# A change to a kernel

A Trainium2 kernel in Tile. Each change is traced through the code before it is run; then its result is given, and at the end why.

## The inputs

From the reference program:

~~~python
D_MODEL = 1024
BATCH = 1
SEQ = 1024
DEPTH = 2
GRID_W = 64
CTX_LEN = 256
N_MIXERS = 2
N_RWKV = (DEPTH + 1) // 2
N_ATTN = DEPTH // 2
RWKV_HEAD = 64
RWKV_HEADS = D_MODEL // RWKV_HEAD
DECAY_LORA = 64
AAA_LORA = 64
GATE_LORA = 128
GN_EPS = 64e-5
ATTN_HEAD = 64
ATTN_HEADS = D_MODEL // ATTN_HEAD
KV_HEADS = 4
KV_GROUP = ATTN_HEADS // KV_HEADS
Q_BLOCK = 128
ROPE_THETA = 10000.0
D_FF = 4 * D_MODEL
NORM_EPS = 1e-6
kernel_name = "hybrid_rwkv7_gqa_dit_block"
_drawn_inputs = setup_inputs
def setup_inputs(seed: int = 0) -> dict:
    key = jax.random.key(seed)
    ks = iter(jax.random.split(key, 48))
    D = D_MODEL
    nrm = lambda shape, std: jax.random.normal(next(ks), shape, jnp.float32) * std
    uni = lambda shape, lo, hi: jax.random.uniform(next(ks), shape, jnp.float32, lo, hi)
    qkv_w = (ATTN_HEADS + 2 * KV_HEADS) * ATTN_HEAD
    return {
        "x": nrm((BATCH, SEQ, D), 1.0),
        "c": nrm((BATCH, D), 1.0),
        "ctx": nrm((BATCH, CTX_LEN, D), 1.0),
        "c_ctx": nrm((D,), 1.0),
        "w_mod": nrm((DEPTH, D, 6 * D), 0.5 * D ** -0.5),
        "b_mod": nrm((DEPTH, 6 * D), 0.01),
        "norm_mix": 1.0 + nrm((DEPTH, D), 0.05),
        "norm_mlp": 1.0 + nrm((DEPTH, D), 0.05),
        "mlp_w1": nrm((DEPTH, D, D_FF), D ** -0.5),
        "mlp_w2": nrm((DEPTH, D_FF, D), D_FF ** -0.5),
        "rwkv_mu": uni((N_RWKV, 6, D), 0.0, 1.0),
        "rwkv_wr": nrm((N_RWKV, D, D), D ** -0.5),
        "rwkv_wk": nrm((N_RWKV, D, D), D ** -0.5),
        "rwkv_wv": nrm((N_RWKV, D, D), D ** -0.5),
        "rwkv_wo": nrm((N_RWKV, D, D), D ** -0.5),
        "rwkv_w0": uni((N_RWKV, 2, D), -4.0, 1.0),
        "rwkv_w1": nrm((N_RWKV, 2, D, DECAY_LORA), D ** -0.5),
        "rwkv_w2": nrm((N_RWKV, 2, DECAY_LORA, D), 0.5 * DECAY_LORA ** -0.5),
        "rwkv_a0": nrm((N_RWKV, 2, D), 0.1),
        "rwkv_a1": nrm((N_RWKV, 2, D, AAA_LORA), D ** -0.5),
        "rwkv_a2": nrm((N_RWKV, 2, AAA_LORA, D), 0.5 * AAA_LORA ** -0.5),
        "rwkv_g1": nrm((N_RWKV, D, GATE_LORA), D ** -0.5),
        "rwkv_g2": nrm((N_RWKV, GATE_LORA, D), GATE_LORA ** -0.5),
        "rwkv_k_k": 0.85 + nrm((N_RWKV, D), 0.05),
        "rwkv_k_a": 1.0 + nrm((N_RWKV, D), 0.05),
        "rwkv_r_k": nrm((N_RWKV, RWKV_HEADS, RWKV_HEAD), 0.1),
        "rwkv_ln_w": 1.0 + nrm((N_RWKV, D), 0.05),
        "rwkv_ln_b": nrm((N_RWKV, D), 0.01),
        "attn_wqkv": nrm((N_ATTN, D, qkv_w), D ** -0.5),
        "attn_q_norm": 1.0 + nrm((N_ATTN, ATTN_HEAD), 0.05),
        "attn_k_norm": 1.0 + nrm((N_ATTN, ATTN_HEAD), 0.05),
        "attn_wo": nrm((N_ATTN, ATTN_HEADS * ATTN_HEAD, D), (ATTN_HEADS * ATTN_HEAD) ** -0.5),
        "final_norm": 1.0 + nrm((D,), 0.05),
    }
def setup_inputs(seed=0):
    import zlib
    import numpy as np
    out = dict(_drawn_inputs(seed))
    spreads = {}
    factors = {'ctx': 2.69,
     'norm_mix': 3.235,
     'rwkv_w1': 5.583,
     'rwkv_w2': 5.604,
     'rwkv_a0': 7.787,
     'rwkv_k_k': 200.0,
     'rwkv_k_a': 4.688,
     'rwkv_ln_w': 34.191,
     'rwkv_ln_b': 200.0,
     'attn_q_norm': 48.557,
     'attn_k_norm': 40.773,
     'norm_mlp': 8.0}
    for name, (base, spread) in spreads.items():
        noise = np.random.default_rng([zlib.crc32(name.encode()), seed]).standard_normal(out[name].shape)
        drawn = base * np.exp(spread * noise) if base else spread * noise
        out[name] = __import__('jax').numpy.asarray(drawn.astype(out[name].dtype))
    for name, factor in factors.items():
        out[name] = (out[name] * factor).astype(out[name].dtype)
    return out
~~~

## The kernel

This version passes the check below. Parts that the changes do not touch are left out, as marked.

~~~python
import collections
import itertools
from contextlib import ExitStack
import numpy as np
import concourse.bass as bass
import concourse.tile as tile
from concourse import mybir
F32 = mybir.dt.float32
F32R = mybir.dt.float32r
AF = mybir.ActivationFunctionType
ALU = mybir.AluOpType
AX = mybir.AxisListType
PSUM = bass.MemoryType.PSUM
DRAM = bass.MemoryType.DRAM
D = 1024
KT = 8
NL = 1024
NX = 256
NT = NL + NX
FF = 4096
H = 64
TB = [(0, 512), (512, 512), (1024, 256)]
PB = 256
NC = PB // 32
# ... lines 25 to 32 left out
def layout(i):
# ... lines 34 to 59 left out
    ln = np.asarray(i["rwkv_ln_w"])[0].reshape(4, 2, 2, H)
# ... lines 61 to 100 left out
class K:
    def __init__(self, tc, I, O, ctx, dbg):
        self.tc, self.nc, self.I, self.O, self.ctx, self.dbg = tc, tc.nc, I, O, ctx, dbg
        self.const = ctx.enter_context(tc.tile_pool(name="const", reuse_waits="tile", bufs=1))
        self.dram = ctx.enter_context(tc.tile_pool(name="dram", reuse_waits="tile", bufs=1, space=DRAM))
        self.c, self.S, self.tables = {}, {}, None
# ... lines 107 to 118 left out
    def order(self, late, early):
        self.tc.add_manual_dep(late.ins, early.ins.name, mybir.DependencyInfo(mybir.DependencyClass.NoSync, mybir.DependencyReason.DATA), reason="order")
# ... lines 121 to 151 left out
def mod_part(k, l, c, pool, psum, tag, halves=None):
    nc, W, M = k.nc, 512, 4
    ps = psum.tile([128, 512], F32, name="ps_mod", tag=tag)
    for half in range(2):
        if halves:
            ws = [halves.tile([128, NT], F32, name="wmod", tag=t)[:, :2 * W].rearrange("p (k w) -> p k w", k=2) for t in ("hid_h", "hid_l")]
        else:
            ws = [pool.tile([128, 4, W], F32, name="wmod", tag="wmod")]
# ... lines 160 to 162 left out
        for _ in range(4):
# ... lines 164 to 168 left out
    ps = psum.tile([128, 512], F32, name="ps_mod", tag=tag)
# ... lines 170 to 174 left out
def drain(*gens):
    for g in gens:
        for _ in g:
            pass
def weave(main, n, *tracks):
    state = [[0, *t, *(0, n)[len(t) - 2:]] for t in tracks]
    for i, _ in enumerate(main):
        for t in state:
            while i >= t[3] and t[0] < t[1] * (i + 1 - t[3]) / (t[4] - t[3]):
                t[0] += 1
                next(t[2], None)
    drain(*(t[2] for t in state))
def _chain(gens):
    for g in gens:
        yield from g
# ... lines 190 to 199 left out
    nc.scalar.activation(y, y, AF.Exp, scale=-0.5)
# ... lines 201 to 204 left out
def load_w(k, pools, src, n, eng="gpsimd"):
# ... lines 206 to 217 left out
        ps = psum.tile([128, 512], F32, name="ps_pj", tag=tag)
# ... lines 219 to 229 left out
def project_wide(k, ws, xs, psum, blocks, tag="pj"):
    nc = k.nc
    out = [[(t0, n, psum.tile([128, 512], F32, name="ps_pj", tag=tag)) for t0, n in blocks] for _ in ws]
    for kt in range(KT):
        xh, xl = xs[kt]
        sl = slice(kt * 128, kt * 128 + 128)
        for (hi, lo), parts in zip(ws, out):
# ... lines 237 to 240 left out
def mix(k, h, ct, j, out, t0=0, n=NT, pool=False):
# ... lines 242 to 245 left out
    else:
        nc.scalar.activation(out[:, :n], h[:, t0:t0 + n], AF.Copy, scale=om)
    e = min(t0 + n, NL)
    if t0 < NL:
        rows = lambda a, b: a[:, b:b + e - t0].rearrange("p (r c) -> p r c", c=64)
        kind = ct // 2
        if kind == 0:
            o, i = rows(out, 0)[:, :, 1:], rows(h, t0)[:, :, :63]
        elif kind == 1:
            o, i = rows(out, 0)[:, :, :63], rows(h, t0)[:, :, 1:]
# ... lines 256 to 258 left out
        else:
            b = min(e, NL - 64)
            o, i = out[:, 0:b - t0], h[:, t0 + 64:b + 64]
        nc.vector.scalar_tensor_tensor(o, i, mu, o, ALU.mult, ALU.add)
    if t0 + n > NL:
        if ct < 4:
            o, i = out[:, NL + 1 - t0:NT - t0], h[:, NL:NT - 1]
        else:
            o, i = out[:, NL - t0:NT - 1 - t0], h[:, NL + 1:NT]
        nc.vector.scalar_tensor_tensor(o, i, mu, o, ALU.mult, ALU.add)
class Norm:
# ... lines 270 to 283 left out
    def rstd(self, psum, tag):
        k, nc, e = self.k, self.k.nc, self.blocks[-1][0] + self.blocks[-1][1]
        m, y, t = (self.col[:, j, :e // 128] for j in range(3))
        ps = psum.tile([128, 512], F32, name="ps_n", tag=tag)
# ... lines 288 to 290 left out
        for t0, n in self.blocks:
# ... lines 292 to 295 left out
            nc.scalar.copy(self.acc[:, t0:t0 + n], ps[:, :n])
    def apply(self, ct, x, t0, n, gain, shift, out):
        nc, s = self.k.nc, 0 if t0 < NL else 1
        nc.vector.tensor_tensor(out, x[:, t0:t0 + n], self.acc[:, t0:t0 + n], ALU.mult)
        nc.gpsimd.tensor_scalar(out, out, gain[:, ct, s:s + 1], shift[:, ct, s:s + 1], ALU.mult, ALU.add)
    def apply_split(self, x, gain, shift, xs):
        nc = self.k.nc
        for ct, (hi, lo) in enumerate(xs):
            for b, (t0, n) in enumerate(self.blocks):
                s, sl = int(t0 >= NL), slice(t0, t0 + n)
# ... lines 306 to 309 left out
def rwkv_consts(k):
    k.ctile("PT", [128, KT, 2, 41], pool=k.rc)
    k.ctile("zr", [128, KT, NT // 128, 2], pool=k.rc)
    dt = lambda n, shape: k.dram.tile(shape, F32, name="d_" + n, tag="d_" + n)
    S = k.S
    S["lg1"] = dt("lg1", [128, NT])
    S["h"] = [dt(f"h{ct}", [128, NT]) for ct in range(KT)]
# ... lines 317 to 328 stand in the diff
    k.nc.vector.tensor_tensor(rkb, rk, k.c["bones"][:, 0:128:64].unsqueeze(1).to_broadcast([128, KT, 2]), ALU.mult)
def lora1(k, h, j, nm, xw, wp, pw):
    nc = k.nc
    wl = wp.tile([128, KT, 128], F32, name="wl", tag="wl", bufs=1)
    nc.sync.dma_start(out=wl, in_=k.I[nm])
    for t0, n in TB:
        ps = pw.tile([128, 512], F32, name="ps_lo", tag="pw")
# ... lines 336 to 347 left out
        for hid, own, oth in ((f, slice(0, 64), slice(64, 128)), (b, slice(64, 128), slice(0, 64))):
            nc.scalar.copy(hid[own], t[own, :n])
# ... lines 350 to 352 left out
def phase_a(k, hs, ps, ls, pg):
    tc, nc, S = k.tc, k.nc, k.S
    hp = hs.enter_context(tc.tile_pool(name="hp", reuse_waits="tile", bufs=1, side="right"))
    h = [hp.tile([128, NT], F32, name=f"h{ct}", tag=f"h{ct}") for ct in range(KT)]
    pt = ps.enter_context(tc.tile_pool(name="pt", reuse_waits="tile", bufs=1, space=PSUM))
    with ExitStack() as e2:
        xp = e2.enter_context(tc.tile_pool(name="xp", reuse_waits="tile", bufs=1))
        wp = e2.enter_context(tc.tile_pool(name="wmp", reuse_waits="tile", bufs=2))
        sp = e2.enter_context(tc.tile_pool(name="sqp", reuse_waits="tile", bufs=3))
        x = []
        for ct in range(KT):
            t = xp.tile([128, NT], F32, name=f"x{ct}", tag=f"x{ct}")
            nc.sync.dma_start(out=t, in_=k.I["xt"][ct])
            x.append(t)
        nm = Norm(k, xp, (sp, "n_sq"), TB)
        for ct in range(KT):
            nm.add(ct, x[ct])
        drain(*(mod_part(k, 0, c, wp, pt, "pt") for c in range(4)))
        g0 = mod_gain(k, 0, 1, "norm_mix0", "g_mix0")
        pn = e2.enter_context(tc.tile_pool(name="pn", reuse_waits="tile", bufs=3, space=PSUM))
# ... lines 373 to 379 left out
    pp = ps.enter_context(tc.tile_pool(name="pp", reuse_waits="tile", bufs=4, space=PSUM))
    xw = hs.enter_context(tc.tile_pool(name="xw", reuse_waits="tile", bufs=5, side="right"))
    xh = ls.enter_context(tc.tile_pool(name="xh", reuse_waits="tile", bufs=8))
    w1 = ls.enter_context(tc.tile_pool(name="w1", reuse_waits="tile", bufs=2))
    w2 = ls.enter_context(tc.tile_pool(name="w2", reuse_waits="tile", bufs=3))
    ev = ls.enter_context(tc.tile_pool(name="ev", reuse_waits="tile", bufs=2))
    def mixed(h, kt, j, xw, pool=False):
        a = xh.tile([128, NT], F32R, name="xhi", tag="xhi")
        l = xh.tile([128, NT], F32R, name="xlo", tag="xlo")
        for t0, n in TB:
            t = xw.tile([128, 512], F32, name="xj", tag="xj")
            mix(k, h, kt, j, t, t0, n, pool)
            nc.scalar.copy(a[:, t0:t0 + n], t[:, :n])
# ... lines 393 to 396 left out
    def outputs(nm, wn, xs, kp=None):
        for ct in range(KT):
            wts = [load_w(k, (w1, w2), k.I[wn][ct][:, a * 4:a * 4 + 4].rearrange("p k m -> p (k m)"), 512) for a in range(2)]
            e = []
            for part in project(k, wts, xs, pp, TB[2:] + TB[:2] if nm == "v" else TB, KT, fine=True):
                yield
                if part is None:
                    continue
                t0, n, ps = part
                t = kp.tile([128, 512], F32, name="pj_k", tag="pj_k", bufs=4) if kp else ev.tile([128, 512], F32, name="pj_sb", tag="pj_sb")
                nc.scalar.copy(t[:, :n], ps[:, :n])
                if nm == "v":
                    v_tokens(k, t, ct, t0, n, ev, pt)
                    if t0 == NL:
                        v_rows(k, ct, 32, 40)
                    elif t0 + n == NL:
# ... lines 413 to 416 left out
            if kp:
                kk_norm(k, e, ct, kp, pt)
    def late():
        xs = []
        with tc.tile_pool(name="xw2", reuse_waits="tile", bufs=2) as xw2:
# ... lines 422 to 428 left out
    wm = hs.enter_context(tc.tile_pool(name="wm", reuse_waits="tile", bufs=1, side="right"))
    mods = _chain([mod_part(k, l, c, wm, pg, "g") for l, c in [(0, c) for c in range(4, 12)] + [(1, c) for c in range(4)]])
    lora = lambda j, nm: lora1(k, h, j, nm, xw, xw, k.pw)
    with tc.tile_pool(name="kkp", reuse_waits="tile", bufs=1) as kp:
# ... lines 433 to 439 left out
        ps = pt.tile([128, 512], F32, name="ps_kk", tag="pt")
        nc.tensor.matmul(ps[:, :n], k.c["bones"], sq[:, t0:t0 + n], start=True, stop=True)
        nc.scalar.activation(sq[:, t0:t0 + n], ps[:, :n], AF.Ln, bias=k.c["eps"][:, 1:2])
    nc.scalar.activation(sq, sq, AF.Exp, scale=-0.5)
# ... lines 444 to 452 left out
    ps = pt.tile([128, 4, 128], F32, name="ps_vt", tag="pt")
# ... lines 454 to 463 left out
def first_chunk(d, blk):
    return 0 if blk == 4 else NC + (3 - blk if d else blk) * NC
class Prep:
    def __init__(self, k, wk, ip, pw, pg):
        nc = k.nc
        self.k, self.wk, self.ip, self.pw, self.pg, self.inv = k, wk, ip, pw, pg, iter(())
        for n in ("smask", "gmask"):
            k.cload(n, pool=wk)
    def weights(self, ct):
        k, nc, wk = self.k, self.k.nc, self.wk
        raw = wk.tile([128, 2, 2, 128], F32, name="l2raw", tag="KB", bufs=2)
        nc.sync.dma_start(out=raw, in_=k.I["lo2"][:, :, :, ct * 128:ct * 128 + 128])
        hi = wk.tile([128, 2, 2, 128], F32R, name="l2hi", tag="l2hi")
        lo = wk.tile([128, 2, 2, 128], F32R, name="l2lo", tag="l2lo")
        nc.scalar.copy(hi, raw)
        nc.gpsimd.tensor_tensor(lo, raw, hi.bitcast(F32), ALU.subtract)
        return hi, lo
    def fetch(self, U, ct, blk, u0, d, B):
        B["in"] = self.wk.tile([128, 3, PB], F32, name="ld", tag="ld", bufs=3)
        self.k.nc.sync.dma_start(out=B["in"], in_=self.k.S["in"][ct][:, :, blk * PB:blk * PB + PB])
    def half(self, U, ct, blk, u0, d, B):
        k, nc, S, wk = self.k, self.k.nc, self.k.S, self.wk
        t0, n0 = blk * PB, first_chunk(d, blk)
        at = slice(None) if d == 0 else slice(NC - 1, None, -1)
        ch = lambda a: a.rearrange("p (c t) -> p c t", t=CL)
        pr, ct2 = divmod(ct, 2)
        if d == 0:
            if U["ct"] != ct:
                U["wts"], U["ct"] = self.weights(ct), ct
            B["wts"], B["kd"] = U["wts"], []
        yield
        wts, (rt, kt, kn) = B["wts"], (B["in"][:, j] for j in range(3))
        ps = self.pw.tile([128, 2, PB], F32, name="ps_l2", tag="pw")
        for i in range(2):
            for j in range(2):
                mm = nc.tensor.matmul(ps[:, i, :], wts[j][:, i, d, :], k.c[f"hid_{('lw1', 'la1')[i]}{d}"][:, t0:t0 + PB],
# ... lines 500 to 502 left out
        s = wk.tile([128, NC, 33], F32, name="sgw", tag="sgw", bufs=2)
        nc.gpsimd.memset(s[:, :, 0:1], 0.0)
        nc.scalar.activation(s[:, :, 1:33], ps[:, 0].rearrange("p (c t) -> p c t", t=CL), AF.Tanh, bias=k.c["hw0"][:, d, ct:ct + 1], scale=0.5)
        a = wk.tile([128, PB], F32, name="av", tag="av", bufs=2)
        nc.scalar.activation(a, ps[:, 1], AF.Tanh, bias=k.c["ha0"][:, d, ct:ct + 1], scale=0.5)
        yield
        nc.scalar.activation(s[:, :, 1:33], s[:, :, 1:33], AF.Identity, bias=k.c["eps"][:, 3:4], scale=0.5)
        kd = wk.tile([128, PB], F32, name="kd", tag="kd", bufs=4)
        B["kd"].append(kd)
        nc.scalar.activation(kd, a, AF.Identity, bias=k.c["omhka"][:, 0, ct:ct + 1], scale=k.c["hka"][:, 0, ct:ct + 1])
# ... lines 513 to 518 left out
        PX = wk.tile([128, NC, 33], F32, name="PX", tag="PX", bufs=2)
        nc.scalar.activation(PX, s, AF.Exp, scale=DECAY_C)
        PM = s
        nc.scalar.activation(PM, s, AF.Exp, scale=-DECAY_C)
        yield
        nc.scalar.copy(k.c["PT"][:, ct, d, n0 + 1 - d:n0 + 1 - d + NC], PM[:, at, 32])
        KB = wk.tile([128, NC, 2, CL], F32, name="KB", tag="KB", bufs=2)
        AR = wk.tile([128, NC, 64], F32, name="AR", tag="AR", bufs=2)
# ... lines 527 to 530 left out
        nc.vector.scalar_tensor_tensor(KB[:, at, 1 - ct2], ch(a), -0.5, pi, ALU.mult, ALU.mult)
        yield
        nc.vector.tensor_tensor(AR[:, at, 32:64], ch(rt), pq, ALU.mult)
        nc.vector.tensor_tensor(KB[:, at, ct2], ch(kd), pi, ALU.mult)
        yield
        G = wk.tile([128, NC, 64], F32, name="G", tag=f"G{d}")
        KT_ = wk.tile([128, NC // 2, 2, 32, 2], F32, name="KT", tag=f"KT{d}")
        for c in range(2):
            nc.vector.transpose(KT_[:, :, :, :, c], KB[:, c::2])
        mask = k.c["gmask"].rearrange("p (a b e) -> p a b e", a=2, b=2)[:, ct2, d].unsqueeze(1).to_broadcast([128, NC, 64])
        if "Lr" not in U:
            U["Lr"] = [wk.tile([128, 32, 32], F32, name=f"Lr{e}", tag=f"Lr{e}") for e in range(2)]
        gk = self.pg.tile([128, NC, 64], F32, name="ps_g", tag="g")
        for c in range(NC):
            for h in range(2):
                rows, anti = slice(h * 64, h * 64 + 64), slice(64 - h * 64, 128 - h * 64)
                mm = nc.tensor.matmul(gk[anti, c, :], KB[rows, c].rearrange("p b t -> p (b t)"), AR[rows, c, :], start=True, stop=True,
                                 tile_position=(h * 64, 64 - h * 64))
            if c == NC // 2 - 1:
# ... lines 550 to 554 left out
        for h in range(2):
            q = QUAD[ct2, h] * 32
            nc.scalar.copy(U["Lr"][d][q:q + 32, u0:u0 + NC, :], gk[q:q + 32, :, 0:32])
        yield
        yield
        for t, anti in ((AR, 0), (G, 1)):
            for half in range(2):
                nc.sync.dma_start(out=own_rows(S["ST"], pr, ct2 * 2 + d, n0, half, anti), in_=t[half * 64:half * 64 + 64].rearrange("p (i c) e -> p i (c e)", c=2))
# ... lines 563 to 569 stand in the diff
            nc.gpsimd.tensor_tensor(zs, B["kd"][0], B["kd"][1], ALU.add)
            nc.gpsimd.tensor_tensor(zs, rt, zs, ALU.mult)
            ps = self.pw.tile([128, 2, 2], F32, name="ps_z", tag="pw")
            for b in range(2):
                nc.tensor.matmul(ps[:, b, :], zs[:, b * 128:b * 128 + 128], k.c["rkb"][:, ct], start=True, stop=True)
            nc.scalar.copy(k.c["zr"][:, ct, blk * 2:blk * 2 + 2, :], ps)
        yield
    def invert(self, Lr, dst, engs):
        k, nc, ip = self.k, self.k.nc, self.ip
        M = ip.tile([128, 2, 32, 32], F32, name="Tm", tag="Tm")
        N = [ip.tile([128, 32, 32], F32, name="Tn", tag=f"Tn{d}") for d in range(2)]
# ... lines 581 to 586 left out
        for i in range(31):
            for d in range(2):
                e = getattr(nc, engs[d])
                s = i if d == 0 else 31 - i
                rows, cols = (slice(s + 1, 32), slice(0, s + 1)) if d == 0 else (slice(0, s), slice(s, 32))
                r, w = rows.stop - rows.start, cols.stop - cols.start
                t = ip.tile([128, 256], F32, name="To", tag=f"To{d}")
                o = t[:, :r * w].rearrange("p (a b) -> p a b", b=w)
                e.tensor_tensor(o, M[:, d, rows, s:s + 1].to_broadcast([128, r, w]), N[d][:, s:s + 1, cols].to_broadcast([128, r, w]), ALU.mult)
                e.tensor_tensor(N[d][:, rows, cols], N[d][:, rows, cols], o, ALU.add)
                yield
        out = ip.tile([128, 32, 2, 32], F32, name="TTo", tag="Tm")
# ... lines 599 to 601 left out
        for pr, u0, nch, n0 in dst:
            nc.sync.dma_start(out=granules(k.S["ST"], pr, 8, n0, nch), in_=out[:, u0:u0 + nch].rearrange("p (i c) d j -> p i (c d j)", c=2))
        yield
    def units(self, kinds, eng):
        work = []
        for p in kinds:
            U = {"ct": None}
            if p is None:
                todo = [(ct, 4, (ct // 2 * NC,) * 2) for ct in range(KT)]
                U["dst"] = [(e, e * NC, NC, 0) for e in range(4)]
            else:
                todo = [(p * 2 + e, blk, tuple(first_chunk(d, blk) - NC for d in range(2))) for e in range(2) for blk in range(4)]
                U["dst"] = [(p, 0, 32, NC)]
            for i, (ct, blk, u0) in enumerate(todo):
                B = {}
                for d in range(2):
                    work.append((U, (U, ct, blk, u0[d], d, B), i == len(todo) - 1 and d == 1))
            U["pace"] = 2 * 34 / (2 * len(todo) * PREP_II - 8)
        active, tick, pend = [], 0, 0.0
        self.fetch(*work[0][1])
        while work or active:
            if tick % PREP_II == 0 and work:
                U, args, last = work.pop(0)
                active.append((self.half(*args), U, last))
                if args[4] == 0 and len(work) > 1:
                    self.fetch(*work[1][1])
            tick += 1
            pend += active[-1][1]["pace"]
            while pend >= 1:
                next(self.inv, None)
                pend -= 1
            for a in list(active):
                g, U, last = a
                with self.k.tc.high_priority(offset=1500):
                    more = next(g, 1) is None
                if more:
                    yield
                else:
                    active.remove(a)
                    if last:
                        drain(self.inv)
                        self.inv, pend = self.invert(U["Lr"], U["dst"], (next(eng), next(eng))), 0.0
                        for _ in range(4):
                            next(self.inv)
PREP_II = 5
PREP_PIECES = 80 * 13
INV_PIECES = 68
LEAD = -14
LAG = 6
class Lanes:
    def __init__(self, k, es):
        tc, nc = k.tc, k.nc
        sb = lambda n, b: es.enter_context(tc.tile_pool(name=n, reuse_waits="tile", bufs=b))
        ps = lambda n, b: es.enter_context(tc.tile_pool(name=n, reuse_waits="tile", bufs=b, space=PSUM))
# ... lines 656 to 686 stand in the diff
    def __init__(self, k, L, pr, y):
        self.k, self.L, self.pr, self.y = k, L, pr, y
        self.seen = set()
# ... lines 690 to 696 stand in the diff
        i, c = divmod(s, 2)
# ... lines 698 to 706 stand in the diff
        T = self.T
        xu = L.px.tile([128, 2, 2, 64], F32, name="ps_x", tag="xu")
# ... lines 709 to 715 stand in the diff
            q = QUAD[ct2, h] * 32
            nc.tensor.matmul(xu[q:q + 32, 1, d, :], T[:, d, q // 32, :], X[:, d, :], start=True, stop=True, tile_position=(0, q))
        lo, hi = sorted((2 * gf + c, 2 * gb + 1 - c))
        first = lo not in self.seen
        self.seen |= {lo, hi}
# ... lines 721 to 727 stand in the diff
            i2, c2 = divmod(s + 1, 2)
            pst = L.pss.tile([128, 2, 2, 64], F32, name="ps_s", tag="s")
            for ct2, h, d in units:
                nc.tensor.matmul(pst[h * 64:h * 64 + 64, ct2, d, :], ls[:, h, ln, d, ct2, :, c], sv(h, ct2, d), start=True, stop=True, tile_position=(0, h * 64))
# ... lines 732 to 738 stand in the diff
            q = QUAD[ct2, h] * 32
            L.last = nc.tensor.matmul(psy[q:q + 32, d ^ rev, :], stack(ct2, h, d, 32), sv(h, ct2, d), start=True, stop=True, tile_position=(0, q))
        o = self.y[:, lo:hi + 1:hi - lo, :]
        if first:
            nc.scalar.copy(o, psy)
        else:
            nc.vector.tensor_tensor(o, o, psy, ALU.add)
    def run(self):
        for s in range(self.n):
            if self.pr % 2 and s % 2 == 0 and s // 2 + 1 < len(self.seq):
                self.L.load(self.k, self.pr // 2, s // 2 + 1)
            yield from self.step(s)
            yield
def side_by_side(*gens):
    gens = list(gens)
    while gens:
        for g in list(gens):
            try:
                next(g)
# ... lines 758 to 768 stand in the diff
    def __init__(self, k, pr, y, pool):
        nc = k.nc
        self.k, self.pr, self.y, self.pool = k, pr, y, pool
        self.t = pool.tile([128, 8], F32, name=f"ro_t{pr}", tag=f"ro_t{pr}")
        self.st = pool.tile([128, 3, 40], F32, name=f"ro_st{pr}", tag=f"ro_st{pr}", bufs=1)
    def gates(self):
        for a in range(2):
            for h in range(2):
                q = QUAD[a, h] * 32
                for c in range(4):
                    self.k.nc.vector.tensor_copy(self.st[q:q + 32, 2, c::4], self.k.c["zr"][c * 32:c * 32 + 32, self.pr * 2 + a, :, h])
# ... lines 780 to 783 left out
    def center(self, b, late):
        nc, st = self.k.nc, self.st
        sl, yb = self.block(b)
        nc.vector.tensor_reduce(st[:, 0, sl], yb, AX.X, ALU.add)
        nc.vector.tensor_scalar(st[:, 0, sl], st[:, 0, sl], -1.0 / H, 0.0, ALU.mult, ALU.add)
        yield
        (nc.vector if late else nc.gpsimd).tensor_tensor(yb, yb, self.wide(st[:, 0, sl]), ALU.add)
        yield
        sq = self.pool.tile([128, 8, 64], F32, name="ro_sq", tag="ro_sq")
        if late:
            nc.scalar.activation(sq, yb, AF.Square)
        else:
            nc.gpsimd.tensor_tensor(sq, yb, yb, ALU.mult)
        yield
        nc.vector.tensor_reduce(st[:, 1, sl], sq, AX.X, ALU.add)
        yield
    def scale(self, b, late):
        k, nc, st = self.k, self.k.nc, self.st
        sl, yb = self.block(b)
        rsqrt(k, st[:, 0, sl], st[:, 1, sl], 1.0 / H, k.c["eps"][:, 2:3], st[:, 1, sl], self.t)
        yield
        nc.vector.tensor_tensor(yb, yb, self.wide(st[:, 0, sl]), ALU.mult)
        yield
        (nc.vector if late else nc.gpsimd).tensor_tensor(yb, yb, k.c["lnq"][:, self.pr].unsqueeze(1).to_broadcast([128, 8, 64]), ALU.mult)
        yield
    def bonus(self, b, pool):
        nc = self.k.nc
        sl, yb = self.block(b)
        v = pool.tile([128, 8, 64], F32, name="ro_v", tag="ro_v", bufs=1) if self.pr % 2 else self.pool.tile([128, 8, 64], F32, name="ro_v", tag="ro_sq")
        for a, h in itertools.product(range(2), range(2)):
            q = QUAD[a, h] * 32
            self.sent = nc.sync.dma_start(out=v[q:q + 32], in_=self.k.S["V"][a, h, :, b * 4:b * 4 + 4, :, self.pr].rearrange("s g c e -> s (g c) e"))
        nc.gpsimd.tensor_tensor(v, v, self.wide(self.st[:, 2, sl]), ALU.mult)
        nc.vector.tensor_tensor(yb, yb, v, ALU.add)
    def out(self, b, wk, pw, tag, xs):
        k, nc, pr, y, t0 = self.k, self.k.nc, self.pr, self.y, b * PB
        self.bonus(b, wk)
        yield
        pg = pw.tile([128, 2, PB], F32, name="ps_gt", tag=tag)
        for a in range(2):
            ct = pr * 2 + a
            nc.tensor.matmul(pg[:, a], k.c["lg2"][:, ct * 128:ct * 128 + 128], k.c["hid_lg1"][:, t0:t0 + PB], start=True, stop=True)
        g = wk.tile([128, 2, PB], F32, name="ro_g", tag="ro_g")
        nc.scalar.copy(g, pg)
        ps = pw.tile([128, 8, 64], F32, name="ps_yt", tag=tag)
# ... lines 829 to 833 left out
        for a in range(2):
            ga = g[:, a]
            nc.vector.scalar_tensor_tensor(ch(ga), ps[:, :, 32 - a * 32:64 - a * 32], k.vec("ln_b", pr * 2 + a), ch(ga), ALU.add, ALU.mult)
            hi, lo = (x[:, t0:t0 + PB] for x in xs[pr * 2 + a])
            nc.scalar.copy(hi, ga)
# ... lines 839 to 841 left out
    return [(pool.tile([128, n], F32R, name=f"xh{ct}", tag=f"xh{ct}"), pool.tile([128, n], F32R, name=f"xl{ct}", tag=f"xl{ct}")) for ct in cts]
def phase_ab(k, xstack):
    tc, nc, S = k.tc, k.nc, k.S
    with ExitStack() as es:
        k.rc = es.enter_context(tc.tile_pool(name="rc", reuse_waits="tile", bufs=1))
# ... lines 847 to 854 stand in the diff
                k.ctile(f"hid_{n}{d}", [128, NT], F32R, pool=rsp)
        rproj, vproj = phase_a(k, hs, ps, ls, pg)
# ... lines 857 to 867 stand in the diff
        y = [yp.tile([128, 40, 64], F32, name=f"y{p}", tag=f"y{p}") for p in range(4)]
        ro = [Readout(k, p, y[p], rn) for p in range(4)]
        def early():
            k.cload("lnq", pool=rn)
            k.tables = nc.scalar.preload_act_table_set("natural_log_exp_and_others")
            k.order(k.tables, L.copied)
            yield from _chain([r.gates() for r in ro])
            for r in ro:
                yield from r.center(4, False)
# ... lines 877 to 889 stand in the diff
        x = [xp.tile([128, NT], F32, name=f"xr{ct}", tag=f"xr{ct}") for ct in range(KT)]
        pr = es.enter_context(tc.tile_pool(name="prd", reuse_waits="tile", bufs=2, space=PSUM))
        pp = es.enter_context(tc.tile_pool(name="pp", reuse_waits="tile", bufs=5, space=PSUM))
        rcn = es.enter_context(tc.tile_pool(name="rcn", reuse_waits="tile", bufs=1, side="right"))
        k.cload("lg2", pool=rcn)
        nc.sync.dma_start(out=k.ctile("hid_lg1", [128, NT], pool=rcn), in_=S["lg1"])
        rg = es.enter_context(tc.tile_pool(name="rg", reuse_waits="tile", bufs=2, side="right"))
# ... lines 897 to 903 stand in the diff
        def part(blocks):
            for ct in range(KT):
                wts = [load_w(k, (w1, w2), k.I["wo"][ct][:, a * 4:a * 4 + 4].rearrange("p k m -> p (k m)"), 512) for a in range(2)]
                for t0, n, ps in project(k, wts, xs, pp, blocks, KT):
                    gated(k, 0, 2, ct, t0, n, ps, x[ct])
# ... lines 909 to 918 stand in the diff
            for ct in range(KT):
                for t0, n in TB:
                    t = tmp.tile([128, 512], F32, name="o_db", tag="ro_z")
                    nc.vector.tensor_tensor(t[:, :n], xs[ct][0][:, t0:t0 + n].bitcast(F32), xs[ct][1][:, t0:t0 + n].bitcast(F32), ALU.add)
                    nc.sync.dma_start(out=k.O["o"][ct][:, t0:t0 + n], in_=t[:, :n])
        for ct in range(KT):
            k.dump("x1", ct, x[ct])
    return xs, x, nm, xp
def gated(k, l, which, ct, t0, n, ps, x):
    g = k.c[f"mod{l}"][:, which * 8 + ct, 0 if t0 < NL else 1:][:, 0:1]
# ... lines 929 to 931 left out
def mlp(k, l, ws, xs, x, blocks, pools, norm):
    nc = k.nc
    w1, w2, hp, tmp, pp = pools
    for c in range(8):
        hid = []
        early = []
        for f in range(4):
            if c == 0 and f == 0:
                early = project_wide(k, ws, xs, pp, blocks)
            elif not early:
# ... lines 942 to 944 left out
            for t0, n, ps in early.pop(0) if early else project(k, [wts], xs, pp, blocks, KT):
# ... lines 946 to 949 left out
                nc.scalar.copy(hi[:, t0:t0 + n], q[:, :n])
# ... lines 951 to 965 left out
        for t0, n, ps in project(k, [wts], xs, pp, blocks, KT):
            gated(k, l, 2, ct, t0, n, ps, x[ct])
        norm.add(ct, x[ct])
def dense_pools(k, es):
# ... lines 970 to 973 left out
    pp = es.enter_context(tc.tile_pool(name="pp", reuse_waits="tile", bufs=8, space=PSUM))
    return w1, w2, tmp, hp, pp
def phase_c(k, xs, x, nm, xp):
    tc, nc, S = k.tc, k.nc, k.S
    S["x2"] = [k.dram.tile([128, NL], F32, name=f"d_x2{ct}", tag=f"d_x2{ct}") for ct in range(KT)]
    with ExitStack() as es:
        w1, w2, tmp, hp, pp = dense_pools(k, es)
        nm.tmp = tmp, "m_q"
        ws = first_weights(k, 0)
        nm.rstd(pp, "pj")
        drain(*(mod_part(k, 1, c, tmp, pp, "pj", hp) for c in range(4, 8)))
        nm.apply_split(x, mod_gain(k, 0, 4, "norm_mlp0", "g_mlp0"), k.c["mod0"][:, 24:32, :], xs)
        nm = Norm(k, xp, (tmp, "m_q"), TB)
        mlp(k, 0, ws, xs, x, TB, (w1, w2, hp, tmp, pp), nm)
        for ct in range(KT):
            nc.sync.dma_start(out=S["x2"][ct], in_=x[ct][:, :NL])
            k.dump("x2", ct, x[ct])
        ws = [load_w(k, k.wp, k.I["wqkv"][8 + c].rearrange("p k m -> p (k m)"), KT * 128) for c in range(2)]
        nm.rstd(pp, "pj")
        drain(*(mod_part(k, 1, c, tmp, pp, "pj", hp) for c in range(8, 12)))
        nm.apply_split(x, mod_gain(k, 1, 1, "norm_mix1", "g_mix1"), k.c["mod1"][:, 0:8, :], xs)
    k.xstack.close()
    return ws
def load_q(k, pools, ct):
    nc, S, qs = k.nc, k.S, []
    for e in range(2):
        o = slice(e * 64, e * 64 + 64)
        Q, Q2 = (pools[ct % len(pools)].tile([128, NL], F32R, name=f"{n}{e}", tag=f"{n}{e}") for n in ("Q", "M"))
# ... lines 1002 to 1006 left out
def maxima(k, cts, qs, mp, pmx, psm, line):
    nc, rows = k.nc, iter(())
    def row(ct, e, mc):
        m = mp.tile([128, 8], F32, name="mq", tag="mq")
        line(nc.vector.tensor_reduce(m, mc, AX.X, ALU.max), "v")
        yield
        ps = psm[0].tile([128, 512], F32, name="ps_mt", tag=psm[1])
        line(nc.tensor.matmul(ps[:8, :128], m, k.c["ident"], start=True, stop=True))
        r = mp.tile([8, 128], F32R, name="mr", tag="mr")
        nc.scalar.activation(r, ps[:8, :128], AF.Copy, scale=-1.0)
        nc.sync.dma_start(out=k.S["mr"][ct][e].rearrange("(t q) -> t q", q=128), in_=r.bitcast(F32))
        nc.sync.dma_start(out=qs[ct][e][1][64:65].bitcast(F32), in_=k.S["mr"][ct][e:e + 1])
    for ct, e in itertools.product(cts, range(2)):
# ... lines 1020 to 1033 left out
        rows = row(ct, e, mc)
    drain(rows)
def phase_d(k, ws, xs, kp, qp, mp):
    tc, nc, S = k.tc, k.nc, k.S
    LB = TB[:2]
    for n in ("qh", "ql"):
        S[n] = [k.dram.tile([128, NL], F32, name=f"d_{n}{ct}", tag=f"d_{n}{ct}") for ct in range(KT)]
# ... lines 1041 to 1043 left out
    k.V = kp.tile([128, 10, 256], F32, name="Vat", tag="Vat")
    qk = k.cload("qkn")
    nc.vector.tensor_scalar(qk[:, 0:1], qk[:, 0:1], 0.125, 0.0, ALU.mult, ALU.add)
    with ExitStack() as es:
# ... lines 1048 to 1050 left out
        wk = es.enter_context(tc.tile_pool(name="wk3", reuse_waits="tile", bufs=2))
        pp = es.enter_context(tc.tile_pool(name="pp", reuse_waits="tile", bufs=6, space=PSUM))
        pt = es.enter_context(tc.tile_pool(name="pt", reuse_waits="tile", bufs=2, space=PSUM))
# ... lines 1054 to 1087 left out
        for t in range(10):
            ps = pp.tile([128, 512], F32, name="ps_pv", tag="pj")
            for kt in range(KT):
                hi, lo = wv[kt // 4]
                ws = slice(kt % 4 * 256, kt % 4 * 256 + 256)
# ... lines 1093 to 1095 left out
        for ct in range(KT):
# ... lines 1097 to 1110 left out
            if ct > 1:
                drain(itertools.islice(mx, MXD))
    return qs
def phase_e(k, outs, qs, qp, mp):
    tc, nc, S = k.tc, k.nc, k.S
    with ExitStack() as es:
        ep = es.enter_context(tc.tile_pool(name="ep", reuse_waits="tile", bufs=2))
        qp = (qp, *(es.enter_context(tc.tile_pool(name=f"qp{i}", reuse_waits="tile", bufs=1, side=side)) for i, side in ((1, "right"), (2, "left"))))
        pst = es.enter_context(tc.tile_pool(name="pst", reuse_waits="tile", bufs=2, space=PSUM))
        pmx = es.enter_context(tc.tile_pool(name="pmx", reuse_waits="tile", bufs=2, space=PSUM))
        psm = es.enter_context(tc.tile_pool(name="psm", reuse_waits="tile", bufs=1, space=PSUM))
        pav = es.enter_context(tc.tile_pool(name="pav", reuse_waits="tile", bufs=1, space=PSUM))
# ... lines 1123 to 1127 left out
        def values(u, p, kt, st):
            ct, half = u
            if kt == 0:
                st["av"] = pav.tile([128, 512], F32, name="ps_av", tag="av")
# ... lines 1132 to 1134 left out
            if kt == 9:
                st["o"] = ep.tile([128, 512], F32, name="ao", tag="ao")
# ... lines 1137 to 1157 left out
        units = [(ct, half) for ct in range(KT) for half in range(2)]
        late, done, post, at, sent = collections.deque(), None, iter(()), 0, 0
        mx = maxima(k, range(1, KT), qs, mp, (pmx, "mx"), (psm, "sm"), line)
        for i, (ct, half) in enumerate(units):
            a, sl, st = ct // 2, slice(half * 512, half * 512 + 512), {}
# ... lines 1163 to 1165 left out
            for kt in range(10):
# ... lines 1167 to 1174 left out
                if kt == 0:
                    first = p
                elif kt == 1:
                    st["acc"] = ep.tile([128, 2, 512], F32, name="acc", tag="acc")
# ... lines 1179 to 1195 left out
        drain(divided(*done))
# ... lines 1197 to 1202 left out
def phase_f(k, xs):
    tc, nc, S = k.tc, k.nc, k.S
    LB = TB[:2]
    with ExitStack() as es:
        xp = es.enter_context(tc.tile_pool(name="xres", reuse_waits="tile", bufs=1))
# ... lines 1208 to 1213 left out
        ws = first_weights(k, 1)
# ... lines 1215 to 1223 left out
def build(tc, I, O, dbg=None):
    with ExitStack() as ctx:
        k = K(tc, I, O, ctx, dbg)
        setup(k)
        with ExitStack() as xstack:
            xs, x, nm, xp = phase_ab(k, xstack)
            k.wp = [ctx.enter_context(tc.tile_pool(name=n, reuse_waits="tile", bufs=b)) for n, b in (("w1", 1), ("w2", 2))]
            ws = phase_c(k, xs, x, nm, xp)
            with ExitStack() as es:
                kp = es.enter_context(tc.tile_pool(name="kp", reuse_waits="tile", bufs=1))
# ... lines 1234 to 1237 left out
                xs = parts(xstack.enter_context(tc.tile_pool(name="xs1", reuse_waits="tile", bufs=1, side="right")), range(KT), NL)
                phase_e(k, xs, qs, qp, mp)
            phase_f(k, xs)
def kernel(**inputs):
# ... lines 1242 to 1245 left out
    for name, a in layout(inputs).items():
        arrays[f"in_{name}"] = a
        I[name] = nc.dram_tensor(f"in_{name}", a.shape, mybir.dt.from_np(a.dtype), kind="ExternalInput").ap()
# ... lines 1249 to 1253 left out
~~~

## The check

Each version is built for the chip and then run in the instruction-level simulator with its race detector on. The run must end, and the outputs must be finite and agree with the reference within bounds. A version can fail by a data race, a semaphore race, a deadlock, NaN or inf, wrong values, a read of memory that it has not written, or a refusal by the build. The simulator fills memory that was never written with NaN and refuses most reads of bytes that still belong to an earlier tile. Tile gives a tile its slot at its first write; tiles of one tag take their slots in the order in which the code first writes them, while other ready work may be reordered; a deadlock over slots is found when the kernel is built.

## Change 1, to the kernel above

~~~diff
--- before.py
+++ after.py
@@ -317,12 +317,12 @@
     S["in"] = [dt(f"in{ct}", [128, 3, NT]) for ct in range(KT)]
     S["vn"] = [dt(f"vn{ct}", [NT, 128]) for ct in range(KT)]
     S["V"] = dt("V", [2, 2, 32, 20, 2, 4, 64])
-    S["LS"] = dt("LS", [2, 20, 2, 32, 4, 2, 2, 2, 64])
-    S["ST"] = dt("ST", [128, 2, 20, 2, 9, 2, 64])
+    S["LS"] = [dt(f"LS{g}", [2, 20, 2, 32, 2, 2, 2, 2, 64]) for g in range(2)]
+    S["ST"] = [dt(f"ST{g}", [128, 20, 2, 9, 2, 64]) for g in range(2)]
 def own_rows(st, pr, u, n, half, anti):
     return granules(st, pr, (half ^ anti) * 4 + u, n, NC, slice(half * 64, half * 64 + 64))
 def granules(st, pr, u, n, num, rows=slice(None)):
-    return st[rows, pr // 2, n // 2:(n + num) // 2, pr % 2, u].rearrange("p i c e -> p i (c e)")
+    return st[pr // 2][rows, n // 2:(n + num) // 2, pr % 2, u].rearrange("p i c e -> p i (c e)")
 def head_sums(k):
     rkb = k.ctile("rkb", [128, KT, 2], pool=k.rc)
     rk = k.c["vec"][:, VEC["r_k"][0], :].unsqueeze(2).to_broadcast([128, KT, 2])
@@ -563,7 +563,7 @@
         for h in range(2):
             for f in range(2):
                 p = slice(h * 64 + f * 32, h * 64 + f * 32 + 32)
-                nc.sync.dma_start(out=S["LS"][h, n0 // 2:n0 // 2 + NC // 2, :, :, pr, d, ct2, f].rearrange("i b s e -> s (i b) e"),
+                nc.sync.dma_start(out=S["LS"][pr // 2][h, n0 // 2:n0 // 2 + NC // 2, :, :, pr % 2, d, ct2, f].rearrange("i b s e -> s (i b) e"),
                                   in_=KT_[p].rearrange("p g b e c -> p (g b) (e c)"))
         if d == 1:
             zs = B["kd"][0]
@@ -656,31 +656,34 @@
         vp = sb("vp", 1)
         self.gp, self.xp = sb("gp", 2), sb("xp2", 2)
         self.bp = sb("bp", 1)
-        self.px, self.pss, self.py = ps("px", 3), ps("pss", 2), ps("py", 2)
-        self.SV = [vp.tile([128, 2, 2, 4, 4, 64], F32, name=f"SV{b}", tag=f"SV{b}") for b in range(2)]
-        self.LS = [[vp.tile([128, 2, 2, 2, 2, 64, 2], F32, name=f"LS{lp}{b}", tag=f"LS{lp}{b}") for b in range(2)] for lp in range(2)]
+        self.px, self.pss, self.py = ps("px", 2), ps("pss", 2), ps("py", 1)
+        self.SV = [vp.tile([128, 2, 2, 4, 2, 64], F32, name=f"SV{b}", tag=f"SV{b}") for b in range(2)]
+        self.LS = [vp.tile([128, 2, 2, 2, 2, 64, 2], F32, name=f"LS{b}", tag=f"LS{b}") for b in range(2)]
         for b, a, h in itertools.product(range(2), range(2), range(2)):
             q = QUAD[a, h] * 32
-            (nc.gpsimd if b else nc.vector).memset(self.SV[b][q:q + 32, h, a], 0.0)
-        for h in range(2):
-            nc.vector.memset(self.SV[0][h * 64:h * 64 + 64, h, :, 0:4:3], 0.0)
-        for t in (self.LS[lp][b] for b in range(2) for lp in range(2)):
+            nc.vector.memset(self.SV[b][q:q + 32, h, a], 0.0)
+        for t in self.LS:
             for h in range(2):
                 rows = slice(h * 64, h * 64 + 64)
                 eye = k.c["ident"][rows, rows].unsqueeze(1).unsqueeze(3).to_broadcast([64, 8, 64, 2])
                 nc.scalar.copy(t[rows, h].rearrange("p l d a e c -> p (l d a) e c"), eye)
         self.ST = {}
-    def load(self, k, lp, i):
+    def start(self, k, g):
+        for h in range(2):
+            k.nc.vector.memset(self.SV[0][h * 64:h * 64 + 64, h, :, 0:4:3], 0.0)
+        self.load(k, g, 0)
+    def load(self, k, g, i):
         nc, S = k.nc, k.S
-        ST, LS, SV = self.gp.tile([128, 2, 9, 2, 64], F32, name="ST", tag=f"ST{lp}"), self.LS[lp][i % 2], self.SV[i % 2]
-        self.ST[lp, i] = ST
-        nc.sync.dma_start(out=ST.rearrange("p l u c e -> p (l u c e)"), in_=S["ST"][:, lp, i].rearrange("p l u c e -> p (l u c e)"))
+        ST, LS, SV = self.gp.tile([128, 2, 9, 2, 64], F32, name="ST", tag="ST"), self.LS[i % 2], self.SV[i % 2]
+        self.ST[g, i] = ST
+        nc.sync.dma_start(out=ST.rearrange("p l u c e -> p (l u c e)"), in_=S["ST"][g][:, i].rearrange("p l u c e -> p (l u c e)"))
         for h in range(2):
             anti = slice(64 - h * 64, 128 - h * 64)
-            nc.sync.dma_start(out=LS[anti, h].rearrange("p l d a e c -> p (l d a e c)"), in_=S["LS"][h, i, :, :, lp * 2:lp * 2 + 2].rearrange("b s l d a f e -> (b s) (l d a f e)"))
-        for a, h, d in itertools.product(range(2), range(2), range(2) if lp == 1 else ()):
+            nc.sync.dma_start(out=LS[anti, h].rearrange("p l d a e c -> p (l d a e c)"), in_=S["LS"][g][h, i].rearrange("b s l d a f e -> (b s) (l d a f e)"))
+        for a, h, d in itertools.product(range(2), range(2), range(2)):
             q = (QUAD[a, h] ^ 1) * 32
-            nc.sync.dma_start(out=SV[q:q + 32, h, a, 2 * d:2 * d + 2].rearrange("p c l e -> p (c l e)"), in_=S["V"][a, h, :, Chain.seq[i][d]].rearrange("s c l e -> s (c l e)"))
+            nc.sync.dma_start(out=SV[q:q + 32, h, a, 2 * d:2 * d + 2].rearrange("p c l e -> p c (l e)"),
+                              in_=S["V"][a, h, :, Chain.seq[i][d], :, g * 2:g * 2 + 2].rearrange("s c l e -> s c (l e)"))
 class Chain:
     seq = [(16 + i, 19 - i) for i in range(4)] + [(i, 15 - i) for i in range(16)]
     n = 40
@@ -690,7 +693,7 @@
     def inverses(self, s):
         k, (i, c) = self.k, divmod(s, 2)
         t = self.L.ST[self.pr // 2, i][:, self.pr % 2, 8, c, :].rearrange("p (d j) -> p d j", d=2).unsqueeze(2)
-        self.T = self.L.bp.tile([128, 2, 4, 32], F32, name="T", tag=f"T{self.pr}")
+        self.T = self.L.bp.tile([128, 2, 4, 32], F32, name="T", tag=f"T{self.pr % 2}")
         k.nc.gpsimd.tensor_tensor(self.T, t.to_broadcast([128, 2, 4, 32]), k.c["qmask"].unsqueeze(1).to_broadcast([128, 2, 4, 32]), ALU.mult)
     def step(self, s):
         k, nc, pr, L = self.k, self.k.nc, self.pr, self.L
@@ -698,9 +701,9 @@
         both = lambda c: slice(c, 4 - c, 3 - 2 * c)
         gf, gb = self.seq[i]
         rev, lp, ln = gf > gb, pr // 2, pr % 2
-        ST, ls, SV = L.ST[lp, i], L.LS[lp][i % 2], L.SV[i % 2]
+        ST, ls, SV = L.ST[lp, i], L.LS[i % 2], L.SV[i % 2]
         stack = lambda ct2, h, d, o: ST[:, ln, h * 4 + ct2 * 2 + d, c, o:o + 32]
-        sv = lambda h, ct2, d: SV[:, h, ct2, 2 * d + (c ^ d), pr, :]
+        sv = lambda h, ct2, d: SV[:, h, ct2, 2 * d + (c ^ d), ln, :]
         units = [(ct2, h, d) for d in range(2) for ct2 in range(2) for h in range(2)]
         if s == 0:
             self.inverses(0)
@@ -709,7 +712,7 @@
         for ct2, h, d in units:
             q = QUAD[ct2, h] * 32
             nc.tensor.matmul(xu[q:q + 32, 0, d, :], stack(ct2, h, d, 0), sv(h, ct2, d), start=True, stop=True, tile_position=(0, q))
-        X = L.xp.tile([128, 2, 64], F32, name="X", tag=f"X{pr}")
+        X = L.xp.tile([128, 2, 64], F32, name="X", tag=f"X{ln}")
         L.copied = nc.scalar.copy(X, xu[:, 0])
         yield
         for ct2, h, d in units:
@@ -721,7 +724,7 @@
         for ct2 in range(2):
             for h in range(2):
                 q = QUAD[ct2, h] * 32
-                (nc.vector.tensor_copy if first and ct2 == h == 0 else nc.scalar.copy)(SV[q:q + 32, h, ct2, both(c), pr, :], xu[q:q + 32, 1])
+                (nc.vector.tensor_copy if first and ct2 == h == 0 else nc.scalar.copy)(SV[q:q + 32, h, ct2, both(c), ln, :], xu[q:q + 32, 1])
         yield
         if s + 1 < self.n:
             self.inverses(s + 1)
@@ -732,7 +735,7 @@
             for h in range(2):
                 rows = slice(h * 64, h * 64 + 64)
                 pt = k.c["PT"][rows, pr * 2:pr * 2 + 2, :, s + 1].unsqueeze(3).to_broadcast([64, 2, 2, 64])
-                nc.vector.tensor_tensor(L.SV[i2 % 2][rows, h, :, both(c2), pr, :], pst[rows], pt, ALU.mult)
+                nc.vector.tensor_tensor(L.SV[i2 % 2][rows, h, :, both(c2), ln, :], pst[rows], pt, ALU.mult)
         yield
         psy = L.py.tile([128, 2, 64], F32, name="ps_y", tag="y")
         for ct2, h, d in units:
@@ -758,11 +761,11 @@
                 yield
             except StopIteration:
                 gens.remove(g)
-STAGES = (0, 5, 10, 11)
+STAGES = (0, 2, 4, 5)
 def staggered(gens):
-    for t in range(16 * Chain.n + 16):
+    for t in range(8 * Chain.n + 4):
         for l, g in enumerate(gens):
-            if t >= 4 * l and (t - 4 * l) % 16 in STAGES:
+            if t >= 4 * l and (t - 4 * l) % 8 in STAGES:
                 next(g, None)
         yield
 class Readout:
@@ -847,8 +850,8 @@
         rwkv_consts(k)
         head_sums(k)
         pw = k.pw = es.enter_context(tc.tile_pool(name="pw", reuse_waits="tile", bufs=1, space=PSUM))
-        ips, rs, ws, ls, hs, ps = (ExitStack() for _ in range(6))
-        pg = ps.enter_context(tc.tile_pool(name="pg", reuse_waits="tile", bufs=2, space=PSUM))
+        gs, ips, rs, ws, ls, hs, ps = (ExitStack() for _ in range(7))
+        pg = gs.enter_context(tc.tile_pool(name="pg", reuse_waits="tile", bufs=2, space=PSUM))
         rsp = rs.enter_context(tc.tile_pool(name="rs", reuse_waits="tile", bufs=1, side="right"))
         for n in ("lw1", "la1"):
             for d in range(2):
@@ -857,11 +860,11 @@
         hs.close()
         ip = ips.enter_context(tc.tile_pool(name="ip", reuse_waits="tile", bufs=1, side="right"))
         wk = ws.enter_context(tc.tile_pool(name="wk", reuse_waits="tile", bufs=1, side="right"))
-        prep, eng = Prep(k, wk, ip, pw, pg), iter(['gpsimd', 'gpsimd', 'gpsimd', 'vector', 'gpsimd', 'vector', 'gpsimd', 'vector', 'gpsimd', 'vector'])
+        prep, eng = Prep(k, wk, ip, pw, pg), iter(['gpsimd', 'gpsimd'] + ['gpsimd', 'vector'] * 4)
+        units = prep.units((None, 0, 1, 2, 3), eng)
         drain(itertools.islice(rproj, 13))
-        weave(_chain([rproj, vproj]), 6 * KT - 13 + 4 + 6 * KT - LEAD, (PREP_PIECES, prep.units((0, 1, 2, None, 3), eng)))
-        drain(prep.inv)
-        for st in (ps, ls, ws):
+        weave(_chain([rproj, vproj]), 6 * KT - 13 + 4 + 6 * KT, (PREP_PIECES * 3 // 5, itertools.islice(units, PREP_PIECES * 3 // 5)))
+        for st in (ps, ls):
             st.close()
         rn = es.enter_context(tc.tile_pool(name="rn", reuse_waits="tile", bufs=1))
         yp = es.enter_context(tc.tile_pool(name="yp", reuse_waits="tile", bufs=1))
@@ -877,13 +880,19 @@
                 yield from r.scale(4, False)
         with ExitStack() as cs:
             L = Lanes(k, cs)
+            n = 8 * Chain.n + 4
             with tc.issue_after(k.late.ins):
-                for lp in range(2):
-                    L.load(k, lp, 0)
-            middle = _chain([_chain([r.center(b, False), r.scale(b, False)]) for b in (1, 2) for r in ro])
-            weave(staggered([Chain(k, L, p, y[p]).run() for p in range(4)]), 16 * Chain.n + 16, (4 * 4 + 4 * 7, early(), 16 * 5, 16 * 31), (8 * 7, middle, 16 * 33))
-        ips.close()
-        rs.close()
+                L.start(k, 0)
+            weave(staggered([Chain(k, L, p, y[p]).run() for p in (0, 1)]), n, (PREP_PIECES * 2 // 5, units))
+            drain(prep.inv)
+            for st in (ws, ips, rs):
+                st.close()
+            L.start(k, 1)
+            whole = _chain([_chain([r.center(b, False), r.scale(b, False)]) for b in (1, 2, 0, 3) for r in ro[:2]])
+            middle = _chain([_chain([r.center(b, False), r.scale(b, False)]) for b in (1, 2) for r in ro[2:]])
+            weave(staggered([Chain(k, L, p, y[p]).run() for p in (2, 3)]), n, (4 * 4 + 4 * 7, early(), 8 * 5, 8 * 20), (8 * 7, whole, 8 * 20, 8 * 33),
+                  (4 * 7, middle, 8 * 33))
+        gs.close()
         xs = parts(xstack.enter_context(tc.tile_pool(name="xs", reuse_waits="tile", bufs=1, side="right")), range(KT))
         k.xstack = xs_top = xstack.enter_context(ExitStack())
         xp = xs_top.enter_context(tc.tile_pool(name="xres", reuse_waits="tile", bufs=1, side="right"))
@@ -897,7 +906,7 @@
         w1, w2 = (es.enter_context(tc.tile_pool(name=n, reuse_waits="tile", bufs=2)) for n in ("w1", "w2"))
         outs = lambda b: _chain([r.out(b, rg, pr, "ro", xs) for r in ro])
         def ends():
-            for r in ro:
+            for r in ro[2:]:
                 yield from side_by_side(*(r.center(b, True) for b in (0, 3)))
                 yield from side_by_side(*(r.scale(b, True) for b in (0, 3)))
         nm = Norm(k, xp, (rn, "ro_sq"), TB)
@@ -909,10 +918,10 @@
                     yield
                 nm.add(ct, x[ct], blocks)
         end = ends()
-        weave(_chain([outs(b) for b in (4, 1, 2)]), 24, (4 * 14 // 2, end))
+        weave(_chain([outs(b) for b in (4, 1, 2)]), 24, (2 * 14 // 2, end))
         for ct in range(KT):
             k.order(nc.sync.dma_start(out=x[ct], in_=k.I["xt"][ct]), ro[ct % 4].sent)
-        weave(part([(NL, NX), (PB, 2 * PB)]), 16, (4 * 14 // 2, end, 0, 8), (16, _chain([outs(0), outs(3)]), 8))
+        weave(part([(NL, NX), (PB, 2 * PB)]), 16, (2 * 14 // 2, end, 0, 8), (16, _chain([outs(0), outs(3)]), 8))
         drain(part([(0, PB), (3 * PB, PB)]))
         tmp = rg
         if k.dbg and "o" in k.O:
~~~

### Trace

1. Hunks in diff order.
 - DRAM scratch `LS` and `ST` become lists of two, by pair group. `granules` indexes `st[pr // 2]`.
 - `half` writes `S["LS"][pr // 2]` at `pr % 2`.
 - `Lanes`: PSUM `px` 3→2, `py` 2→1. `SV`, `LS`, `ST` hold one group, and a new `start` zeroes the state and loads granule 0.
 - `Chain`: tags `T`, `X` by parity. `SV` is indexed by `ln`.
 - `STAGES`/`staggered`: period 8.
 - `phase_ab`: `pg` moves to stack `gs`; units order is `(None, 0, 1, 2, 3)`. Three fifths of the prep goes before the lanes and the rest beside chains 0 and 1. `ws, ips, rs` close between groups.
 - Readout tracks move, and `ends` covers `ro[2:]`.

2. Shapes. `LS{g}` is [h 2, i 20, b 2, s 32, l 2, d 2, a 2, f 2, e 64]. The index `[h, 4 granules, :, :, pr % 2, d, ct2, f]` leaves i, b, s, e, which matches the pattern. The load has (b s) = 64 rows and (l d a f e) = 1024 elements. The SBUF side `LS[anti, h]` has 2·2·2·64·2 = 1024. `ST{g}[:, i]` has 2·9·2·64 = 2304 elements, equal to the tile. The V load moves [32, 2, 128] on both sides. All agree.

3. PSUM. In the lanes: `pw` 1, `pg` 2, `px` 2, `pss` 2, `py` 1, so 8 banks. In projection: `pw` 1, `pg` 2, `pt` 1, `pp` 4, again 8. `gs` closes after the `cs` block, so the pools nest. Closed.

4. SBUF during group 0. The lane pools go from 32768+32768+36864+4096+4096 = 110592 bytes to 16384+16384+18432+2048+2048 = 55296, which frees 55296. `wk` now stays open. Its printed tiles are KB 4096, l2hi/l2lo 4096, ld 9216, sgw 2112, av 2048, kd 4096, PX 2112, AR 4096, G 4096, KT 4096, Lr 8192, gmask 1024 = 49280, plus `smask`. The printed lines show no growth over the old peak. Tiles in left-out lines cannot be added. On the right side the pools close in the order wk, ip, rs, the reverse of opening.

5. Does stale SV matter in group 1? `start` zeroes columns `0:4:3` of the state rows, which are exactly `both(0)`. Each load refills the V rows. The X rows keep old finite values, as they already do when `SV[i % 2]` returns at i = 2. The identity half of `LS` is never overwritten, because loads go to `anti` rows. Tile tracks these overlaps. Closed.

6. Lane cadence. `step` has three printed yields and `run` adds one, against four stages 0, 2, 4, 5. Chain 1's last stage falls at 4 + 8·39 + 5 = 321, under 324. Granule i+1 is loaded by the odd chain at t = 4 + 16i. Chain 0 first needs it in `self.inverses(s + 1)` at t = 16i + 8 + 4 or shortly after. Two `ST` slots hold i and i+1. Closed.

7. Who writes each ST granule before its load? A load reads `S["ST"][g][:, i]` with all nine u entries of both pairs. Entries 0 to 7 come from `half`; entry 8 comes only from the end of `invert`, `granules(k.S["ST"], pr, 8, n0, nch)`. For kind None this covers n0 = 0, granules 0 to 3. For kinds 0 and 1 it covers n0 = 8, granules 4 to 19. Is kind 1's inverse in the program before granule 4 is loaded?

8. `units` by hand. One half starts every 5 ticks, 16 halves per kind. The kinds are None (halves 0–15), 0 (16–31), 1 (32–47), 2 and 3. Some yields of `half` are in left-out lines; `PREP_PIECES = 80 * 13` gives 13 per half. With 13, the pieces yielded by tick 5m are about 13m − 11. The slice of 1040·3//5 = 624 ends near tick 244. Half 47 starts at tick 235 and ends near 248, so it is still active when the first weave ends.

9. `self.invert` for kind 1 is created only when half 47 ends, near tick 249. Four pieces run at once, and the rest at pace 68/(16·5 − 8) = 0.944 a tick. Its 69 pieces end near tick 317, about piece 813. That lies 189 pieces into the second track, near lane tick 146 at 416/324 pieces per tick.

10. The load of granule 4. Chain 1 at s = 6 has s//2 + 1 = 4, at t = 4 + 8·6 = 52. By then the track has given about 67 pieces, so piece 691, near tick 270. Kind 1's inverse has made about 24 of its 69 pieces, and its output DMA is not emitted. The old code had `drain(prep.inv)` before any lane. The new one comes only after the group 0 weave, and nothing replaces it before `L.start(k, 0)`.

11. Could Tile delay the load until the inverse is written? It derives dependencies from accesses already traced. The later write can only be ordered after the earlier read. So `ST0[:, 4]`, pair 1, u = 8 is read from DRAM bytes that no instruction has yet written. Chain 1's `T` would take them through `self.L.ST[...][:, self.pr % 2, 8, c, :]` for step 8. Granules 5 to about 9 have the same gap.

12. Are kind None and kind 0 covered? Kind None's inverse is out by the time kind 0 ends. Kind 0's is out at the latest when kind 1's last half ends and `drain(self.inv)` is called, tick 249, piece about 636. That is within the first dozen lane pieces, far before t = 52. Half 47's own G and LS stores also land there. Only kind 1 is late. If `half` yielded 11 times or fewer, the inverse would be out at about piece 684 and just make it, so the count of 13 carries the finding.

13. Group 1 loads after `drain(prep.inv)` and finds everything written. The engine list has 10 names for five inversions. `ends` leaves out pairs 0 and 1, whose blocks 0 and 3 `whole` handles, and block 4 is in `early`. No fault is seen there.

14. Forecast: the layout, banks and cadence hold. The certain fault, on every schedule if a half yields 13 times, is the load of granule 4 in group 0 ahead of pair 1's inverses. It should show first as a read of never-written DRAM, with NaN as its consequence. The remaining doubt is the yield count in the left-out lines.

Verdict before the run: it reads memory that it has not written, or goes out of bounds (chance of passing: 22 in 100).

### Result

The version produced NaN or inf.

~~~text
NonfiniteError: d_in2_120 has 32768 nan elements, 33.33333333333333%
~~~

## Trying a fix

The message is about DRAM scratch `S["in"][2]`. `fetch` reads `[128, 3, PB]`, 98304 elements; 32768 is one of its three rows, likely r, which `rproj` writes. `rproj` has given 13 of 48 pieces, about two channel tiles, and then runs 6 per tile beside 624/87 = 7.2 prep pieces a step: 43 per tile. The new order `(None, 0, 1, 2, 3)` spends two halves, 26 pieces, per tile, and even fetches `ct` 2 when half 2 starts. The changed order set it off. Kinds 0 and 1 must lead; None third keeps it clear of all eight tiles. Granule 0 then needs None's inverse at `L.start`. Step 10's late inverse is the same slip: in this patch the slice passes half 47, and `drain(prep.inv)` precedes the lanes.

~~~diff
--- before.py
+++ after.py
@@ -862,7 +862,8 @@
         wk = ws.enter_context(tc.tile_pool(name="wk", reuse_waits="tile", bufs=1, side="right"))
         prep, eng = Prep(k, wk, ip, pw, pg), iter(['gpsimd', 'gpsimd'] + ['gpsimd', 'vector'] * 4)
-        units = prep.units((None, 0, 1, 2, 3), eng)
+        units = prep.units((0, 1, None, 2, 3), eng)
         drain(itertools.islice(rproj, 13))
-        weave(_chain([rproj, vproj]), 6 * KT - 13 + 4 + 6 * KT, (PREP_PIECES * 3 // 5, itertools.islice(units, PREP_PIECES * 3 // 5)))
+        weave(_chain([rproj, vproj]), 6 * KT - 13 + 4 + 6 * KT, (PREP_PIECES * 2 // 3, itertools.islice(units, PREP_PIECES * 2 // 3)))
+        drain(prep.inv)
         for st in (ps, ls):
             st.close()
@@ -884,5 +885,5 @@
             with tc.issue_after(k.late.ins):
                 L.start(k, 0)
-            weave(staggered([Chain(k, L, p, y[p]).run() for p in (0, 1)]), n, (PREP_PIECES * 2 // 5, units))
+            weave(staggered([Chain(k, L, p, y[p]).run() for p in (0, 1)]), n, (PREP_PIECES // 3, units))
             drain(prep.inv)
             for st in (ws, ips, rs):
~~~

None's last fetch now starts with half 44, near piece 561, while `rproj` ends near piece 290. Kind 1 fetches `ct` 2 near piece 171, against about 48. At 13 yields half 47 ends near piece 639, inside the slice of 693, so the drain writes the third inverse before `L.start`. Kinds 2 and 3 still run beside group 0. The risks are the hidden yield count, the left-out use of `Lr`, and a fault in the lanes not yet reached. Chance of passing: 74 in 100.

The patched version passed the check.

The run confirms that the patched version passes; it was not run on a chip. The patch cures the early fetch. The early drain was not tested alone. "Kinds 0 and 1 must lead" is too strong: with kind 0 alone ahead of `None`, ct 7's fetch comes near piece 353, after `rproj`. That the missing row is r and that `rproj` writes it, the six pieces per tile and the 13 yields rest on left-out lines.

## Why change 1 failed

The rule, from the code and the message: a read placed before its producer in program order is not held back by Tile; the later write waits for the read.

In change 1 the fetch of ct 2, block 4, is issued inside the 16th prep piece, during the weave's third item, when `rproj` has yielded 13 + 3 = 16 times. At 6 yields per ct, ct 2 covers yields 13 to 18, and block 4 comes last in `TB`.

The original order `(0, 1, 2, None, 3)` protected these lines: kind 0 needs only ct 0 and 1, and `None` came after three kinds. A chip would read stale DRAM, so it is harmed too (not run).

The trace in hindsight. The outcome was reached by a wrong cause. Steps 7 to 12 decided it with the pair 1 inverses, and no step asked who writes `S["in"]` before `fetch` reads it.

Step 14 is false: "It should show first as a read of never-written DRAM" at granule 4. The first event is the read of `d_in2`, at about prep piece 16, not 691.

Recounted, the late inverse stands as a second fault if a half yields 13 times; no run shows it. The patched version lacks it: half 47 ends near piece 639, inside the slice of 693, and `drain(prep.inv)` then emits the third inverse before `L.start(k, 0)`.

Steps 8 to 10 and 12 rest on the yield count in left-out lines. The results do not settle that doubt.

To carry over. When work units are reordered in a generator woven beside its producer, take each unit's earliest prefetch and count how far the producer has got by then, for every `ct` it reads; Tile will not wait for a write that comes later in the program.
